# A change to a kernel

A Trainium2 kernel in Tile. Each change is traced through the code before it is run; then its result is given, and at the end why.

## The inputs

From the reference program:

~~~python
D_MODEL = 1024
BATCH = 1
SEQ = 2048
DEPTH = 1
PLE_DIM = 256
EPS = 1e-6
GM_WIDTH = 512
GM_GROUPS = 8
GM_CHUNK = 128
HG_HEADS = 4
HG_KEY = 128
HG_VAL = 128
HG_CHUNK = 64
HG_KW = HG_HEADS * HG_KEY
HG_VW = HG_HEADS * HG_VAL
IN_SPLITS = [GM_WIDTH, GM_WIDTH, HG_KW, HG_KW, HG_VW, HG_VW, D_MODEL, D_MODEL]
IN_COLS = sum(IN_SPLITS)
N_GROUPS = 4
EXP_PER_GROUP = 8
N_EXPERTS = N_GROUPS * EXP_PER_GROUP
TOP_K = 2
D_EXPERT = 512
MOE_BLOCK = 128
kernel_name = "hybrid_gmlp_hgrn2_hmoe_block"
_drawn_inputs = setup_inputs
def setup_inputs(seed: int = 0) -> dict:
    key = jax.random.key(seed)
    ks = jax.random.split(key, 24)
    def nrm(k, shape, scale):
        return jax.random.normal(k, shape, jnp.float32) * scale
    def gain(k, shape):
        return 1.0 + 0.05 * jax.random.normal(k, shape, jnp.float32)
    L = DEPTH
    return {
        "x": nrm(ks[0], (BATCH, SEQ, D_MODEL), 1.0),
        "p": nrm(ks[1], (DEPTH, BATCH, SEQ, PLE_DIM), 1.0),
        "g_mix": gain(ks[2], (L, D_MODEL)),
        "w_in": nrm(ks[3], (L, D_MODEL, IN_COLS), D_MODEL ** -0.5),
        "gm_ln_g": gain(ks[4], (L, GM_WIDTH)),
        "gm_ln_b": nrm(ks[5], (L, GM_WIDTH), 0.02),
        "gm_w_sp": nrm(ks[6], (L, GM_GROUPS, GM_CHUNK, GM_CHUNK), 0.1 * GM_CHUNK ** -0.5),
        "gm_b_sp": gain(ks[7], (L, GM_GROUPS, GM_CHUNK)),
        "w_up_a": nrm(ks[8], (L, GM_WIDTH, D_MODEL), GM_WIDTH ** -0.5),
        "hg_lb_param": gain(ks[9], (L + 1, HG_KW)),
        "hg_norm_g": gain(ks[10], (L, HG_VW)),
        "w_up_b": nrm(ks[11], (L, HG_VW, D_MODEL), HG_VW ** -0.5),
        "w_out": nrm(ks[12], (L, D_MODEL, D_MODEL), D_MODEL ** -0.5),
        "g_ffn": gain(ks[13], (L, D_MODEL)),
        "w_grp": nrm(ks[14], (L, D_MODEL, N_GROUPS), D_MODEL ** -0.5),
        "w_exp": nrm(ks[15], (L, D_MODEL, N_EXPERTS), D_MODEL ** -0.5),
        "w1": nrm(ks[16], (L, N_EXPERTS, D_MODEL, D_EXPERT), D_MODEL ** -0.5),
        "w3": nrm(ks[17], (L, N_EXPERTS, D_MODEL, D_EXPERT), D_MODEL ** -0.5),
        "w2": nrm(ks[18], (L, N_EXPERTS, D_EXPERT, D_MODEL), D_EXPERT ** -0.5),
        "g_ple": gain(ks[19], (L, D_MODEL)),
        "w_pg": nrm(ks[20], (L, D_MODEL, D_MODEL), D_MODEL ** -0.5),
        "w_ple": nrm(ks[21], (L, PLE_DIM, D_MODEL), PLE_DIM ** -0.5),
        "g_final": gain(ks[22], (D_MODEL,)),
    }
def setup_inputs(seed=0):
    import zlib
    import numpy as np
    out = dict(_drawn_inputs(seed))
    spreads = {}
    factors = {'gm_ln_g': 26.176, 'gm_ln_b': 42.9, 'hg_lb_param': 21.832, 'g_ple': 6.708}
    for name, (base, spread) in spreads.items():
        noise = np.random.default_rng([zlib.crc32(name.encode()), seed]).standard_normal(out[name].shape)
        drawn = base * np.exp(spread * noise) if base else spread * noise
        out[name] = __import__('jax').numpy.asarray(drawn.astype(out[name].dtype))
    for name, factor in factors.items():
        out[name] = (out[name] * factor).astype(out[name].dtype)
    return out
~~~

## The kernel

This version passes the check below. Parts that the changes do not touch are left out, as marked.

~~~python
from contextlib import ExitStack
import concourse.bass as bass
import concourse.tile as tile
from concourse import mybir
from concourse._compat import with_exitstack
from concourse.masks import make_identity
F32 = mybir.dt.float32
F32R = mybir.dt.float32r
BF16 = mybir.dt.bfloat16
I32 = mybir.dt.int32
U32 = mybir.dt.uint32
U8 = mybir.dt.uint8
AF = mybir.ActivationFunctionType
OP = mybir.AluOpType
AX = mybir.AxisListType
SYNC = mybir.DependencyInfo(mybir.DependencyClass.Sync, mybir.DependencyReason.DATA)
NOSYNC = mybir.DependencyInfo(mybir.DependencyClass.NoSync, mybir.DependencyReason.DATA)
PSUM = bass.MemoryType.PSUM
DRAM = bass.MemoryType.DRAM
T = 2048
D = 1024
KT = D // 128
NT = T // 128
TB = 512
NB = T // TB
MB = TB // 128
GW = 512
HW = 512
NH = 4
PLE = 256
NG = 4
EPG = 8
NE = 32
DE = 512
EPS = 1e-6
BIG = 1e30
# ... lines 37 to 48 stand in the diff
LASTP = 2
POOLK = 7,
CUTS = 0, 512, 768, 1024
XB = 6
PB = 5
SB = 3
STEPS = "load+30 product+00 add+20 r add+21 r turn+20 product+01 sigmoid-11 squares+20 squares+21 mult-11 r plus-11 r squares-10 squares-11 sigmoid+00 hi+20 hi+21 r r r lo+20 r lo+21 r r mult+00 r plus+00 r store-20"
LAST1 = "product+00 product+01 product+02 sigmoid-11 r r r r r r r r r r r r store-20 mult-11 plus-11 squares-10 squares-11 scale-10 store-10 sigmoid+00 mult+00 plus+00 sigmoid+01 mult+01 plus+01"
LAST2 = "squares-10 gain-10 some-11 part-10 sigmoid-12 mult-12 plus-12 some-12 root-10 ends-10"
PGE = 3
FIRST = "load+00 W3 load+10 load+20 w0 w1 P0 w2 P1 w3 P2 w4 P3 w5 P4 P5 sig P6 add+00 add+01 turn+00 hi+00 lo+00 hi+01 lo+01 P7 w6 w7 product+00 add+10 add+11 turn+10 squares+00 squares+01 squares+10 squares+11 add+20 add+21 both hi+10 lo+10 hi+11 lo+11 product+01 turn+20 sigmoid+00 hi+20 lo+20 hi+21 lo+21 mult+00 plus+00 squares+20 squares+21 load+30 gfin"
POOLG = 3
FILL = "HHHHFFFFFFFFF"
def bcast_rows(ap, n, parts=128):
    return bass.AP(tensor=ap.tensor, offset=ap.offset, ap=[[0, parts], [1, n]])
def token_rows(vec, tv, pgrp):
    vec.tensor_single_scalar(tv, tv, 1, op=OP.arith_shift_right)
    vec.tensor_scalar(tv, tv, 4.0, pgrp, op0=OP.mult, op1=OP.add)
@with_exitstack
def tile_hybrid_block(ctx: ExitStack, tc: tile.TileContext, a, out):
    nc = tc.nc
    vec, act, pool, pe = nc.vector, nc.scalar, nc.gpsimd, nc.tensor
# ... lines 71 to 74 left out
    const = ctx.enter_context(tc.tile_pool(name="const", bufs=1))
    dram = ctx.enter_context(tc.tile_pool(name="dram", bufs=1, space=DRAM))
    h2_d = dram.tile([T * 4, D // 4], F32, name="h2_d")
    tab_d = dram.tile([(T + 128) * NE, 1], I32, name="tab_d")
# ... lines 79 to 83 left out
    def mm():
        return ps_a.tile([128, 512], F32, name="pa")
    def px():
        return ps_b.tile([128, 512], F32, name="pb")
    ident = const.tile([128, 128], F32, name="ident")
# ... lines 89 to 91 left out
    gate = const.tile([128, NT, 2], F32, name="gate")
    counts = const.tile([1, NE], I32, name="counts")
    codes = const.tile([1, NG], I32, name="codes")
    gple = const.tile([128, KT], F32, name="gple")
    pgrp = const.tile([128, 1], F32, name="pgrp")
    plowf = const.tile([128, 1], F32, name="plowf")
    junk = const.tile([128, 512], BF16, name="junk")
    def after(ins, first):
        tc.add_manual_dep(ins.ins, first.ins.name, NOSYNC, reason="order on one engine")
    def in_order(done):
        prev = {}
        for ins in nc.cur_bb.bb.instructions[done:]:
            if ins.engine in prev:
                tc.add_manual_dep(ins, prev[ins.engine].name, NOSYNC, reason="order on one engine")
            prev[ins.engine] = ins
    def rsqrt(y, v, tmp, on_pool=False):
        vec.tensor_scalar(y.bitcast(I32), v.bitcast(I32), -0.5, 1597463007.0, op0=OP.mult, op1=OP.add)
        for _ in range(3):
# ... lines 110 to 118 left out
    def rms_scale(ss, n, pl, on_pool=False):
        rs = pl.tile([128, n], F32, name="rs")
# ... lines 121 to 126 left out
    with ExitStack() as fin, ExitStack() as route_ctx, ExitStack() as moe_ctx:
        mix_ctx = ExitStack()
        t2 = fin.enter_context(tc.tile_pool(name="t2", bufs=1))
        wple = t2.tile([128, 2, D], F32, name="wple")
        pT = t2.tile([128, 2, TB], F32, name="pT")
        pq = route_ctx.enter_context(tc.tile_pool(name="pq", bufs=1))
        mr = route_ctx.enter_context(tc.tile_pool(name="mr", bufs=1))
        rt = route_ctx.enter_context(tc.tile_pool(name="rt", bufs=1))
        sm = route_ctx.enter_context(tc.tile_pool(name="sm", bufs=2))
        wx = route_ctx.enter_context(tc.tile_pool(name="wx", bufs=8))
        r13 = [fin.enter_context(tc.tile_pool(name="r13a", bufs=4, side="right", reuse_waits="tile"))]
        gran = mix_ctx.enter_context(tc.tile_pool(name="gran", bufs=GB, side="right"))
        wraw = mix_ctx.enter_context(tc.tile_pool(name="wraw", bufs=RB, side="right"))
        mc = mix_ctx.enter_context(tc.tile_pool(name="mc", bufs=1, side="right"))
        wk = mix_ctx.enter_context(tc.tile_pool(name="wk", bufs=UB, side="right"))
        C = {}
# ... lines 143 to 148 left out
        def wgran(src, n2, n3):
            raw = wraw.tile([128, n2, n3], F32, name="wraw", tag="wraw")
# ... lines 151 to 161 left out
        def split(src):
            hi = u("hi", F32R)
            act.activation(hi, src, AF.Copy)
            lo = u("lo", F32R)
            vec.tensor_tensor(lo, src, hi.bitcast(F32), op=OP.subtract)
            return hi, lo
        def fm(w, c0, xs):
# ... lines 169 to 171 left out
            for kh in range(n_k // 4):
                hi, lo = wgran(wv[kh][:, :, c0:c0 + 128], 4, 128)
                for k4 in range(4):
                    k = 4 * kh + k4
                    xhi, xlo = xs[k]
# ... lines 177 to 180 left out
        def tm(w, c0, xs, between=None):
# ... lines 182 to 266 left out
            C["gffn"] = gffn = mr.tile([128, D], F32, name="gffn")
# ... lines 268 to 284 left out
            C["before"] = before = mr.tile([128, 128], BF16, name="before")
# ... lines 286 to 315 left out
                    xt = wx.tile([128, TB], F32, name="xt", tag="xt")
# ... lines 317 to 343 left out
            def __init__(self, b, h, it, h_t):
                self.b, self.h, self.it, self.h_t = b, h, it, h_t
                self.hs = slice(h * 128, (h + 1) * 128)
# ... lines 347 to 429 left out
        def gmlp(h_t, ya):
# ... lines 431 to 445 left out
            for m in range(MB):
                st = sm.tile([128, 6], F32, name="st")
# ... lines 448 to 456 left out
            for j in range(4):
                ps = px()
                for m in range(MB):
                    for g in range(2):
                        c0 = (2 * j + g) * 64
                        pe.matmul(ps[64 * g:64 * g + 64, m * 128:(m + 1) * 128], vt[m][:, c0:c0 + 64],
                                  C["wspT"][:, 2 * j + g], start=True, stop=True)
                t1 = u("t1")
# ... lines 465 to 481 left out
        def ple_turn(raw, to):
            for k in range(2):
                pp = px()
                for m in range(MB):
                    pe.transpose(pp[:, m * 128:(m + 1) * 128], raw[:, m, k * 128:(k + 1) * 128], ident)
                vec.tensor_copy(to[:, k], pp)
        def ple_tile(m, turned, o, cols=range(2)):
            for c in cols:
                cs = slice(512 * c, 512 * c + 512)
# ... lines 491 to 494 left out
        def load_x1(b):
            x1 = []
            for m in range(MB):
                r0 = b * TB + m * 128
                hs = []
                for c in range(2):
                    xr = wx.tile([128, TB], F32, name="x1l", tag="xt") if b + 1 == NB else u("x1")
# ... lines 502 to 517 left out
        def column(k, x1, new):
            pt = px()
# ... lines 520 to 527 left out
        def logits(pl, k, part):
# ... lines 529 to 532 left out
            if k:
                pe.matmul(pl[:100], C["wr"][:, k], hi, start=False, stop=k == KT - 1)
        def router(b, x1, ss, pl, k0, new, new_h):
            pl = pl or mm()
            part = None
            for k in range(k0, KT):
                last, part = part, column(k, x1, new)
                if last:
                    logits(pl, k - 1, last)
                if k == KT - 2:
                    rs = rms_scale(ss, MB, sm)
                if k < KT - 1:
                    yield
            logits(pl, KT - 1, part)
            lt = new("lt")
            act.activation(lt[:100], pl[:100], AF.Copy)
            yield
            pt = px().rearrange("p (m c) -> p m c", m=MB)
            for m in range(MB):
                pe.transpose(pt[:, m, 0:100], lt[:100, m * 128:(m + 1) * 128], ident[:100, :100])
            yield from route(b, pt, rs)
# ... lines 554 to 567 stand in the diff
                yield
        def route(b, pt, rs):
            L = rt.tile([128, MB, 36], F32, name="L")
            act.activation(L, pt[:, :, 0:36], AF.Copy)
            vec.tensor_tensor(L, L, pt[:, :, 64:100], op=OP.add)
            gl = L[:, :, 0:NG]
            gm = rt.tile([128, MB], F32, name="gm")
            vec.tensor_reduce(gm, gl, axis=AX.X, op=OP.max)
            gmb = gm[:, :, None].to_broadcast([128, MB, NG])
            gq = rt.tile([128, MB, NG], F32, name="gq")
            vec.tensor_tensor(gq, gl, gmb, op=OP.is_equal)
            vec.tensor_tensor(gq, gq, C["wt4"], op=OP.mult)
            gw = rt.tile([128, MB], F32, name="gw")
            vec.tensor_reduce(gw, gq, axis=AX.X, op=OP.max)
            for m in range(MB):
                vec.tensor_scalar(gq[:, m], C["wt4"][:, m], gw[:, m:m + 1], -BIG, op0=OP.not_equal, op1=OP.mult)
            ep = rt.tile([128, MB, NE], F32, name="ep")
            vec.tensor_tensor(ep.rearrange("p m (g e) -> p m g e", g=NG),
                              L[:, :, NG:].rearrange("p m (g e) -> p m g e", g=NG),
                              gq[:, :, :, None].to_broadcast([128, MB, NG, EPG]), op=OP.add)
# ... lines 588 to 614 left out
            for m in range(MB):
                for j in range(2):
                    sc = pool.indirect_dma_start(
                        out=tab_d, out_offset=bass.IndirectOffsetOnAxis(ap=ad[:, m, j:j + 1], axis=0),
                        in_=C["tokval"][:, b * MB + m, j:j + 1], in_offset=None)
                    for o in scat:
                        tc.declare_no_dep(sc.ins, o.ins, reason="different slots")
                    scat.append(sc)
# ... lines 623 to 625 left out
            vec.tensor_tensor(ge, gl, gmb, op=OP.subtract)
            vec.tensor_tensor(ge, ge, rs[:, :, None].to_broadcast([128, MB, NG]), op=OP.mult)
            act.activation(ge, ge, AF.Exp)
            pg = rt.tile([128, MB], F32, name="pg")
            vec.tensor_reduce(pg, ge, axis=AX.X, op=OP.add)
            vec.reciprocal(pg, pg)
            ed = rt.tile([128, MB], F32, name="ed")
            vec.tensor_tensor(ed, m8[:, :, 1], m8[:, :, 0], op=OP.subtract)
            vec.tensor_tensor(ed, ed, rs, op=OP.mult)
            act.activation(ed, ed, AF.Exp)
            er = rt.tile([128, MB], F32, name="er")
            vec.tensor_scalar(er, ed, 1.0, None, op0=OP.add)
            vec.reciprocal(er, er)
            gs = slice(b * MB, (b + 1) * MB)
            vec.tensor_tensor(gate[:, gs, 0], er, pg, op=OP.mult)
            vec.tensor_tensor(er, er, ed, op=OP.mult)
            vec.tensor_tensor(gate[:, gs, 1], er, pg, op=OP.mult)
# ... lines 643 to 670 stand in the diff
        gmix = mcols("gmix", a["g_mix"][0], KT)
        h_t = build_h(xs)
        pend = None
        for b in range(NB):
            if b == 0:
                setup_hgrn()
            it = [u("it") for _ in range(MB)]
            for cg in range(2):
                ps = tm(w_in, 2048 + 256 * cg, h_t)
                for m in range(MB):
                    act.activation(it[m][:, cg * 256:cg * 256 + 256], ps[m // 2][:, (m % 2) * 256:(m % 2) * 256 + 256],
                                   AF.Copy)
# ... lines 683 to 686 left out
            for step in HGRN.split():
                if step == "G":
# ... lines 689 to 691 left out
                elif step == "R":
                    next(ro, None)
                else:
                    getattr(hd[int(step[-1])], step[:-1])()
            for _ in ro:
# ... lines 697 to 702 left out
            if b + 1 < NB:
                xs = load_x(b + 1)
            else:
                pturn = {1: pT, 2: pq.tile([128, 2, TB], F32, name="pT2"), 3: pT}
                praw = pq.tile([128, MB, PLE], F32, name="praw")
# ... lines 708 to 713 left out
            x1 = load_x1(b)
# ... lines 715 to 722 left out
            parts = []
# ... lines 724 to 733 left out
        last = router(*pend, u, lambda: h_pair())
        for _ in range(EARLY):
            next(last)
        pt = px()
        pe.matmul(pt[:, 0:NE], C["onesb"], C["acc"], start=True, stop=True)
        vec.tensor_copy(counts, pt[0:1, 0:NE])
        code = sm.tile([1, 3, NG], F32, name="code")
        for j, top in enumerate((128.0, 160.0, 192.0)):
            bit = C["bits"][:, j]
# ... lines 743 to 747 left out
        xe = moe_ctx.enter_context(tc.tile_pool(name="xe", bufs=1, side="right", reuse_waits="tile"))
        rw = moe_ctx.enter_context(tc.tile_pool(name="rw", bufs=1, side="right", reuse_waits="tile"))
        rh_ctx = ExitStack()
        rh = rh_ctx.enter_context(tc.tile_pool(name="rh", bufs=4, side="right", reuse_waits="tile"))
        pgraw = []
        def load_pg(k2, behind=None):
            t = r13[0].tile([128, 2, D], F32, name="pgraw", tag="w13")
            ld = nc.sync.dma_start(t, a["w_pg"][0, 256 * k2:256 * k2 + 256].rearrange("(k p) c -> p k c", p=128))
            if behind:
                after(ld, behind)
            pgraw.extend((t[:, 0], t[:, 1]))
        puts = []
        def load_table():
            for P in range(4):
                nc.sync.dma_start(tokidx[32 * P:32 * P + 32].rearrange("i (q e) -> i q e", e=NE),
                                  tab_d[0:192 * NE].rearrange("(q i e) o -> i q (e o)", i=32, e=NE))
            vec.tensor_copy(traw, tokidx)
            token_rows(vec, tokidx, pgrp)
        def gather(g, idx, e=0, step=1):
            for q in range(g.shape[1]):
                at = e + q * step
                ins = pool.indirect_dma_start(out=g[:, q], out_offset=None, in_=h2_d,
                                              in_offset=bass.IndirectOffsetOnAxis(ap=idx[:, at:at + 1], axis=0),
                                              bounds_check=4 * T - 1, oob_is_err=False)
            return ins
        def put(y, idx):
            n = D // y.shape[1]
            st = pool.indirect_dma_start(out=y_d.rearrange("r (q c) -> (r q) c", q=n),
                                         out_offset=bass.IndirectOffsetOnAxis(ap=idx, axis=0),
                                         in_=y, in_offset=None, bounds_check=2 * T * n - 1, oob_is_err=False)
# ... lines 778 to 1059 stand in the diff
        fs = fin.enter_context(tc.tile_pool(name="fs", bufs=4, side="right", reuse_waits="tile"))
        gfin = fs.tile([128, D], F32, name="gfin", bufs=1)
        y_v = y_d.rearrange("(m p j) d -> m p j d", p=128, j=2)
        class Tile:
            def __init__(self, mt):
                self.mt = mt
                self.xt = fp.tile([128, D], F32, name="xt", bufs=XB)
                nc.sync.dma_start(self.xt, x1_d[mt])
                self.yt = fp.tile([128, 2, D], F32, name="yt", bufs=2)
                self.load = nc.sync.dma_start(self.yt, y_v[mt])
                if mt >= MB:
                    self.pt = fp.tile([128, D], F32, name="pt", bufs=PB)
                    nc.sync.dma_start(self.pt, ple_d[mt])
                self.ps, self.sg = [], {}
                ends = CUTS if mt + 1 == NT else (0, 512, D)
                self.cs = [slice(*e) for e in zip(ends, ends[1:])]
                self.ws = [e.stop - e.start for e in self.cs]
            def add(self, j):
                vec.scalar_tensor_tensor(self.xt, self.yt[:, j], gate[:, self.mt, j:j + 1], self.xt,
                                         op0=OP.mult, op1=OP.add)
            def squares(self, c):
                if c == 0:
                    self.ss = fs.tile([128, 4], F32, name="ss", bufs=6)
                act.activation(junk, self.xt[:, 512 * c:512 * c + 512], AF.Square, accum_out=self.ss[:, c:c + 1])
            def some(self, c):
                act.activation(junk[:, 0:self.ws[c]], self.xt[:, self.cs[c]], AF.Square, accum_out=self.ss[:, c:c + 1])
# ... lines 1086 to 1107 left out
            def hi(self, k2):
                act.activation(self.hhi[:, 4 * k2:4 * k2 + 4], self.pp[k2], AF.Copy)
            def lo(self, k2):
                ks = slice(4 * k2, 4 * k2 + 4)
                vec.tensor_tensor(self.hlo[:, ks], self.pp[k2], self.hhi[:, ks].bitcast(F32), op=OP.subtract)
            def product(self, c):
                cs = self.cs[c]
# ... lines 1115 to 1121 left out
            def sigmoid(self, c):
                self.sg[c] = fp.tile([128, 512], F32, name="sg", bufs=SB)[:, 0:self.ws[c]]
# ... lines 1124 to 1132 left out
            def ends(self, n):
                cs = slice(0, 512), slice(512, D)
# ... lines 1135 to 1160 left out
        ts, done, wpg, turn = {}, [], [], None
        def step(mt, word):
# ... lines 1163 to 1187 left out
                    done.append(fp.tile([128, D], F32, name="pt", bufs=PB))
# ... lines 1189 to 1225 left out
~~~

## The check

Each version is built for the chip and then run in the instruction-level simulator with its race detector on. The run must end, and the outputs must be finite and agree with the reference within bounds. A version can fail by a data race, a semaphore race, a deadlock, NaN or inf, wrong values, a read of memory that it has not written, or a refusal by the build. The simulator fills memory that was never written with NaN and refuses most reads of bytes that still belong to an earlier tile. Tile gives a tile its slot at its first write; tiles of one tag take their slots in the order in which the code first writes them, while other ready work may be reordered; a deadlock over slots is found when the kernel is built.

## Change 1, to the kernel above

~~~diff
--- before.py
+++ after.py
@@ -37,12 +37,10 @@
 GB = 7
 RB = 3
 UB = 30
-MHI = 3
-MLO = 3
+SPL = 5
+W2B = 8
 HGRN = "forget0 R query0 R decay0 og0 R og20 forget1 R att0 query1 state0 decay1 og1 read0 R og21 forget2 R R R norm0 att1 query2 decay2 og2 state1 forget3 read1 R norm1 att2 og22 og3 query3 R state2 decay3 R G og23 att3 G read2 G state3 norm2 G read3 norm3"
-ONE = "m1 s2 s3 s4 p0 p1 p2 s5 p3 s6 g0 p4 s7 p5 w0 a0 p6 p7 w1 g1 b0 a1 b1 t0 t1 x0 b2 b3 l0 e0 e1 y0"
-MORE = "m1 s2 s3 s4 p0 p1 p2 s5 p3 s6 q0 q1 g0 h0 p4 s7 p5 w0 p6 j0 a0 p7 w1 w2 q2 q3 g1 h1 b0 w3 b1 a1 t0 j1 c0 c1 t1 x0 b2 c2 b3 c3 l0 e0 e1 y0 z0"
-SLOW = "s0 p0 s1 p1 s2 p2 s3 p3 g0 s4 p4 s5 p5 s6 p6 s7 p7 g1 a0 w0 b0 w1 b1 a1 b2 b3 y0"
+PART = "h2 l2 P0 P1 h3 l3 T G P2 B0 X h4 l4 B1 h5 l5 x B2 h6 l6 y B3 h7 l7 P3 P4 Y v0 u0 P5 v1 u1 P6 H0 L0 P7 H1 L1 S"
 ORDER = [EPG * g + i for i in range(EPG) for g in (0, 1, 3, 2)]
 EARLY = 4
 E0 = 0, 0, 2, 2
@@ -554,14 +552,13 @@
             for m in range(MB):
                 mt = b * MB + m
                 hx = new_h()
-                for P in range(4):
-                    for c in range(2):
-                        pv = lambda t: t.rearrange("p (k P j) -> p P k j", P=4, j=32)[:, P]
-                        o = hx[P // 2][:, (P % 2) * 256 + c * 128:(P % 2) * 256 + c * 128 + 128]
-                        vec.scalar_tensor_tensor(o.rearrange("p (k j) -> p k j", j=32), pv(x1[m][c]),
-                                                 rs[:, m:m + 1], pv(C["gffn"][:, 512 * c:512 * c + 512]),
+                for c in range(2):
+                    for P in range(2):
+                        cs = slice(256 * P, 256 * P + 256)
+                        jk = lambda t: t.rearrange("p (j k) -> p j k", k=KT)
+                        vec.scalar_tensor_tensor(hx[c][:, cs].rearrange("p (k j) -> p j k", k=KT), jk(x1[m][c][:, cs]),
+                                                 rs[:, m:m + 1], jk(C["gffn"][:, 512 * c:512 * c + 512][:, cs]),
                                                  op0=OP.mult, op1=OP.mult)
-                for c in range(2):
                     (nc.sync if b + 1 == NB else pool).dma_start(
                         h2_d[mt * 512:(mt + 1) * 512].rearrange("(t P) c -> t P c", P=4)[:, 2 * c:2 * c + 2],
                         hx[c].rearrange("p (P f) -> p P f", P=2))
@@ -643,28 +640,25 @@
             yield
         def u_pair():
             return [u("hx") for _ in range(2)]
-        def w13_src(e, n, k, nk, fh):
-            w = (a["w1"], a["w3"])[n][0, e]
-            return w.rearrange("(k p) c -> p k c", p=128)[:, k:k + nk, 256 * fh:256 * fh + 256]
         first = []
+        def behind_rows(ld):
+            for ins in first:
+                tc.add_manual_dep(ld.ins, ins.ins.name, SYNC, reason="the rows come first")
         def load_expert(i):
             e = ORDER[i]
-            w13, w2 = {}, {}
-            for fh in range(2):
-                for kh in range(2):
-                    t = r13[i % 2].tile([128, 4, 2, 256], F32, name="w13r", tag="w13")
-                    for n in range(2):
-                        ld = nc.sync.dma_start(t[:, :, n], w13_src(e, n, 4 * kh, 4, fh))
-                        for ins in first if i else ():
-                            tc.add_manual_dep(ld.ins, ins.ins.name, SYNC, reason="the rows come first")
-                    for h in range(2):
-                        w13[4 * fh + 2 * kh + h] = t[:, 2 * h:2 * h + 2]
-                    yield
+            w13, w2 = [], []
+            for t in range(4):
+                raw = r13[i % 2].tile([128, 2, 2, 512], F32, name="w13r", tag="w13")
+                for n in range(2):
+                    w = (a["w1"], a["w3"])[n][0, e].rearrange("(p k) c -> p k c", k=KT)
+                    ld = nc.sync.dma_start(raw[:, n], w[:, 2 * t:2 * t + 2])
+                    if i:
+                        behind_rows(ld)
+                w13.extend((raw[:, :, 0], raw[:, :, 1]))
+                yield
             for k in range(4):
-                w2[k] = rw.tile([128, 1, D], F32, name="w2r", tag="w2", bufs=7)
-                ld = nc.sync.dma_start(w2[k][:, 0], a["w2"][0, e, 128 * k:128 * k + 128])
-                for ins in first:
-                    tc.add_manual_dep(ld.ins, ins.ins.name, SYNC, reason="the rows come first")
+                w2.append(rw.tile([128, D], F32, name="w2r", tag="w2", bufs=W2B))
+                behind_rows(nc.sync.dma_start(w2[k], a["w2"][0, e, 128 * k:128 * k + 128]))
             yield w13, w2
         loading = load_expert(0)
         xs = load_x(0)
@@ -778,282 +772,227 @@
             for o in puts:
                 tc.declare_no_dep(st.ins, o.ins, reason="rows of other assignments")
             puts.append(st)
-        class Block:
-            def __init__(self, xs, w13, w2, idx, early=None, nxt=None):
-                self.xs, self.w13, self.w2, self.idx, self.nxt = xs, w13, w2, idx, nxt
-                self.early = early
-                if early:
-                    self.parts = {0: early[0][:2]}
+        def turn_rows(to, g):
+            vec.transpose(to.rearrange("p k (q i) -> p k q i", i=32), g.rearrange("p q (k j) -> p k q j", j=32))
+        class Expert:
+            def __init__(self, i):
+                self.e = ORDER[i]
+                self.parts = {}
+                self.py = []
+            def fetch(self):
+                self.rows = rows = xe.tile([128, 6, 256], F32, name="rows", tag="rows", bufs=2)
+                if self.e in ORDER[0:2]:
+                    pool.memset(rows, 0.0)
+                return gather(rows, tokidx, self.e, NE)
+            def X(self):
+                self.xr = xe.tile([128, KT, 192], F32, name="xr", tag="xr", bufs=2)
+                turn_rows(self.xr, self.rows)
+            def x(self):
+                self.xhi = xl.tile([128, KT, 128], F32R, name="xhi", tag="xhi", bufs=2)
+                act.activation(self.xhi, self.xr[:, :, 0:128], AF.Copy)
+            def y(self):
+                self.xlo = xl.tile([128, KT, 128], F32R, name="xlo", tag="xlo", bufs=2)
+                vec.tensor_tensor(self.xlo, self.xr[:, :, 0:128], self.xhi.bitcast(F32), op=OP.subtract)
+            def raw(self, k):
+                return self.w13[k] if k < KT else self.w2[k - KT].rearrange("p (n c) -> p n c", n=2)
+            def hi(self, k):
+                t = xe.tile([128, 2, 512], F32R, name="ehi", tag="ehi", bufs=SPL)
+                act.activation(t, self.raw(k), AF.Copy)
+                self.parts[k] = t, None
+            def lo(self, k):
+                hi = self.parts[k][0]
+                t = xe.tile([128, 2, 512], F32R, name="elo", tag="elo", bufs=SPL)
+                vec.tensor_tensor(t, self.raw(k), hi.bitcast(F32), op=OP.subtract)
+                self.parts[k] = hi, t
+            def P(self, k):
+                if k == 0:
+                    self.ph = [mm() for _ in range(2)]
+                hi, lo = self.parts.pop(k)
+                for w, xp in ((hi, self.xhi), (lo, self.xhi), (hi, self.xlo)):
+                    for n in range(2):
+                        pe.matmul(self.ph[n], xp[:, k], w[:, n], start=k == 0 and w is hi and xp is self.xhi,
+                                  stop=k == KT - 1 and xp is self.xlo)
+            def S(self):
+                self.g = xl.tile([128, 512], F32, name="g", tag="g", bufs=1)
+                act.activation(self.g, self.ph[0], AF.Silu)
+                vec.tensor_tensor(self.g, self.ph[1], self.g, op=OP.mult)
+            def T(self):
+                self.pt = px()
+                for j in range(4):
+                    pe.transpose(self.pt[:, 128 * j:128 * j + 128], self.g[:, 128 * j:128 * j + 128], ident)
+            def G(self):
+                self.ghi = xl.tile([128, 256], F32R, name="ghi", tag="ghi", bufs=1)
+                act.activation(self.ghi, self.pt[:, 0:256], AF.Copy)
+                self.glo = xl.tile([128, 256], F32R, name="glo", tag="glo", bufs=1)
+                vec.tensor_tensor(self.glo, self.pt[:, 0:256], self.ghi.bitcast(F32), op=OP.subtract)
+                self.gt = xl.tile([128, 256], F32, name="gt", tag="gt", bufs=1)
+                act.activation(self.gt, self.pt[:, 256:512], AF.Copy)
+            def B(self, k):
+                if k == 0:
+                    self.py = [px() for _ in range(2)]
+                js = slice(128 * (k % 2), 128 * (k % 2) + 128)
+                if k < 2:
+                    hi, lo = self.parts.pop(KT + k)
+                    pairs = [(self.ghi, hi), (self.ghi, lo), (self.glo, hi)]
                 else:
-                    self.parts = {}
-                self.ph, self.gate, self.gt, self.gs, self.py = {}, {}, {}, {}, []
-            def run(self, steps, chain=True):
-                done = len(nc.cur_bb.bb.instructions)
-                self.ws = {int(step[1:]) for step in steps.split() if step[0] == "w"}
-                for step in steps.split():
-                    getattr(self, step[0])(int(step[1:]))
-                if chain:
-                    in_order(done)
-            def s(self, i):
-                self.parts[i] = wsplit(self.w13(i), (2, 2, 256))
-            def w(self, k):
-                self.parts[8 + k] = wsplit(self.w2[k], (1, D))
-            def m(self, i):
-                hi, lo, raw = self.early[i]
-                lo = xe.tile([128, 2, 2, 256], F32R, name="elo", tag="elo", bufs=MLO)
-                vec.tensor_tensor(lo, raw, hi.bitcast(F32), op=OP.subtract)
-                self.parts[i] = hi, lo
-            def t(self, bb):
-                if self.nxt:
-                    g, raw = self.nxt[1][bb]
-                    vec.transpose(raw.rearrange("p k (q i) -> p k q i", i=32), g.rearrange("p q (k j) -> p k q j", j=32))
-            def x(self, bb):
-                if self.nxt:
-                    act.activation(self.nxt[0][0], self.nxt[1][0][1], AF.Copy)
-            def l(self, bb):
-                if self.nxt:
-                    xhi, xlo = self.nxt[0]
-                    vec.tensor_tensor(xlo, self.nxt[1][0][1], xhi.bitcast(F32), op=OP.subtract)
-            def e(self, i):
-                if self.nxt:
-                    hi, lo, raw = self.nxt[2][i]
-                    act.activation(hi, raw, AF.Copy)
-                    if lo is not None:
-                        vec.tensor_tensor(lo, raw, hi.bitcast(F32), op=OP.subtract)
-            def y(self, bb):
-                y = xe.tile([128, D], F32, name="y", tag="y", bufs=3)
-                act.activation(y[:, 0:512], self.py[2 * bb], AF.Copy)
-                vec.tensor_copy(y[:, 512:], self.py[2 * bb + 1])
-                put(y, self.idx[bb])
-            def out(self, bb, c, k, pairs):
-                if 2 * bb + c == len(self.py):
-                    self.py.append(px())
+                    pairs = [(self.gt, self.raw(KT + k))]
                 for i, (g, w) in enumerate(pairs):
-                    pe.matmul(self.py[2 * bb + c], g, w, start=k == 0 and i == 0, stop=k == 3 and i == len(pairs) - 1)
-        class OneBlock(Block):
-            def p(self, i):
-                fh, kp = divmod(i, 4)
-                if kp == 0:
-                    self.ph[fh] = mm()
-                hi, lo = self.parts.pop(i)
-                xhi, xlo = self.xs
-                for w, xp in ((hi, xhi), (hi, xlo), (lo, xhi)):
-                    for j in range(2):
-                        k = 2 * kp + j
-                        pe.matmul(self.ph[fh], xp[:, k], w[:, j].rearrange("p n c -> p (n c)"),
-                                  start=k == 0 and w is hi and xp is xhi, stop=k == KT - 1 and w is lo)
-            def g(self, fh):
-                ph = self.ph.pop(fh)
-                t = xl.tile([128, 256], F32, name="g", tag="g", bufs=3)
-                act.activation(t, ph[:, 0:256], AF.Silu)
-                vec.tensor_tensor(t, ph[:, 256:], t, op=OP.mult)
-                self.gate[fh] = t
-            def a(self, fh):
-                t = self.gate.pop(fh)
-                pt = mm()[:, 0:256]
-                for j in range(2):
-                    pe.transpose(pt[:, 128 * j:128 * j + 128], t[:, 128 * j:128 * j + 128], ident)
-                ks = {2 * fh, 2 * fh + 1}
-                if ks & self.ws:
-                    self.gs[fh] = gsplit(pt)
-                if ks - self.ws:
-                    self.gt[fh] = xl.tile([128, 256], F32, name="g", tag="g", bufs=3)
-                    act.activation(self.gt[fh], pt, AF.Copy)
-            def b(self, k):
-                js = slice(128 * (k % 2), 128 * (k % 2) + 128)
-                cs = [slice(512 * c, 512 * c + 512) for c in range(2)]
+                    for c in range(2):
+                        pe.matmul(self.py[c], g[:, js], w[:, c], start=k == 0 and i == 0, stop=k == 3)
+            def Y(self):
+                y = xe.tile([128, D], F32, name="y", tag="y", bufs=2)
                 for c in range(2):
-                    if k in self.ws:
-                        (gh, gl), (hi, lo) = self.gs[k // 2], self.parts[8 + k]
-                        pairs = [(gh[:, js], hi[:, 0, cs[c]]), (gh[:, js], lo[:, 0, cs[c]]), (gl[:, js], hi[:, 0, cs[c]])]
-                    else:
-                        pairs = [(self.gt[k // 2][:, js], self.w2[k][:, 0, cs[c]])]
-                    self.out(0, c, k, pairs)
-        class MoreThanOne(OneBlock):
-            def __init__(self, more, xmore, *args):
-                super().__init__(*args)
-                self.more, self.xmore, self.tiles = more, xmore, 128 // more
-                self.qh, self.sums, self.st = {}, {}, {}
-            def q(self, i):
-                fh, kq = divmod(i, 2)
-                if kq == 0:
-                    self.qh[fh] = mm()
-                for k in range(4 * kq, 4 * kq + 4):
-                    w = self.w13(4 * fh + k // 2)[:, k % 2].rearrange("p n c -> p (n c)")
-                    o = self.more * (k % self.tiles)
-                    pe.matmul(self.qh[fh][o:o + self.more], self.xmore[:, k, 0:self.more], w,
-                              start=k < self.tiles, stop=k + self.tiles >= KT, skip_group_check=True)
-            def h(self, fh):
-                self.sums[fh] = xl.tile([128, 512], F32, name="sums", tag="sums", bufs=1)
-                act.activation(self.sums[fh], self.qh.pop(fh), AF.Copy)
-            def j(self, fh):
-                t, m = self.sums.pop(fh), self.more
-                pt = mm()[:, 0:4 * m]
-                for c in range(4):
-                    pe.matmul(pt[:, m * c:m * c + m], t[:, 128 * c:128 * c + 128], pick[m], start=True, stop=True)
-                g = xl.tile([128, 128], F32, name="sg", tag="sg", bufs=2)[:, 0:2 * m]
-                act.activation(g, pt[:, 0:2 * m], AF.Silu)
-                vec.tensor_tensor(g, pt[:, 2 * m:], g, op=OP.mult)
-                self.st[fh] = g
-            def c(self, k):
-                m = self.more
-                js = slice(m * (k % 2), m * (k % 2) + m)
-                n = D // self.tiles
-                if k == 0:
-                    self.pz = px()[:, 0:n]
-                for q in range(self.tiles):
-                    pe.matmul(self.pz[m * q:m * q + m], self.st[k // 2][:, js], self.w2[k][:, 0, n * q:n * q + n],
-                              start=k == 0, stop=k == 3, skip_group_check=True)
-            def z(self, bb):
-                y = xe.tile([128, 512], F32, name="yz", tag="yz", bufs=2)[:, 0:D // self.tiles]
-                act.activation(y, self.pz, AF.Copy)
-                put(y, self.idx[1])
+                    act.activation(y[:, 512 * c:512 * c + 512], self.py[c], AF.Copy)
+                put(y, yi[:, self.e:self.e + 1])
+            def some(self, s):
+                pa, pt, pz = px(), px(), px()
+                for k in range(KT):
+                    for q in range(4):
+                        pe.matmul(pa[32 * q:32 * q + 32, 0:256], self.xr[:, k, 128 + 32 * s:160 + 32 * s],
+                                  self.w13[k][:, :, 128 * q:128 * q + 128], start=k == 0, stop=k == KT - 1,
+                                  skip_group_check=True)
+                t = xl.tile([128, 128], F32, name="sg", tag="sg", bufs=2)
+                act.activation(t, pa[:, 0:128], AF.Silu)
+                vec.tensor_tensor(t, pa[:, 128:256], t, op=OP.mult)
+                pe.transpose(pt[:, 0:128], t, ident)
+                st = xl.tile([128, 128], F32, name="st", tag="sg", bufs=2)
+                vec.tensor_copy(st, pt[:, 0:128])
+                for k in range(4):
+                    for q in range(4):
+                        pe.matmul(pz[32 * q:32 * q + 32, 0:256], st[:, 32 * k:32 * k + 32],
+                                  self.w2[k][:, 256 * q:256 * q + 256], start=k == 0, stop=k == 3,
+                                  skip_group_check=True)
+                yz = xl.tile([128, 256], F32, name="yz", tag="yz", bufs=1)
+                act.activation(yz, pz[:, 0:256], AF.Copy)
+                put(yz, ym[s][:, self.e:self.e + 1])
+            def rest(self):
+                e = self.e
+                n = nc.values_load(counts[0:1, e:e + 1], min_val=0, max_val=T)
+                with tc.For_i(192, n, 128) as r:
+                    tv = xe.tile([128, 4], I32, name="tvd", tag="tvd", bufs=1)
+                    for q in range(4):
+                        pool.dma_start(
+                            tv[32 * q:32 * q + 32],
+                            tab_d[bass.ds(r * NE, 128 * NE)].rearrange("(q i e) o -> i e (q o)", q=4, i=32)[:, e])
+                    yv = xe.tile([128, 1], I32, name="yvd", tag="yvd", bufs=1)
+                    for q in range(4):
+                        vec.tensor_copy(yv[32 * q:32 * q + 32], tv[32 * q:32 * q + 32, q:q + 1])
+                    token_rows(vec, tv, pgrp)
+                    gx = xe.tile([128, 4, 256], F32, name="gx", tag="y", bufs=2)
+                    vec.memset(gx, 0.0)
+                    gather(gx, tv)
+                    xt = xe.tile([128, KT, 128], F32, name="xt", tag="y", bufs=2)
+                    turn_rows(xt, gx)
+                    ph = [mm() for _ in range(2)]
+                    for k in range(KT):
+                        for n in range(2):
+                            pe.matmul(ph[n], xt[:, k], self.w13[k][:, n], start=k == 0, stop=k == KT - 1)
+                    t = xl.tile([128, 512], F32, name="rg", tag="yz", bufs=1)
+                    act.activation(t, ph[0], AF.Silu)
+                    vec.tensor_tensor(t, ph[1], t, op=OP.mult)
+                    pt = px()
+                    for j in range(4):
+                        pe.transpose(pt[:, 128 * j:128 * j + 128], t[:, 128 * j:128 * j + 128], ident)
+                    vec.tensor_copy(t, pt)
+                    py = [mm() for _ in range(2)]
+                    for k in range(4):
+                        for c in range(2):
+                            pe.matmul(py[c], t[:, 128 * k:128 * k + 128], self.w2[k][:, 512 * c:512 * c + 512],
+                                      start=k == 0, stop=k == 3)
+                    yr = xe.tile([128, D], F32, name="yr", tag="y", bufs=2)
+                    for c in range(2):
+                        act.activation(yr[:, 512 * c:512 * c + 512], py[c], AF.Copy)
+                    put(yr, yv)
         def ple():
-            n = 0
             for m4 in range(1, NB):
                 if m4 == 3:
                     ple_turn(praw, pturn[3])
                 for m in range(MB):
-                    if n < len(free):
-                        o = free[n].rearrange("p q c -> p (q c)")
-                    else:
-                        o = xe.tile([128, D], F32, name="po", tag="y", bufs=3)
-                    n += 1
+                    o = xe.tile([128, D], F32, name="po", tag="rows", bufs=2)
                     ple_tile(m, pturn[m4], o)
                     nc.sync.dma_start(ple_d[m4 * MB + m], o)
                     yield
-        def wsplit_tiles(shape):
-            return (xe.tile([128, *shape], F32R, name="ehi", tag="ehi", bufs=MHI),
-                    xe.tile([128, *shape], F32R, name="elo", tag="elo", bufs=MLO))
-        def wsplit(raw, shape):
-            hi, lo = wsplit_tiles(shape)
-            act.activation(hi, raw, AF.Copy)
-            vec.tensor_tensor(lo, raw, hi.bitcast(F32), op=OP.subtract)
-            return hi, lo
-        def gsplit(g):
-            ghi = xl.tile([128, 256], F32R, name="ghi", tag="ghi", bufs=2)
-            act.activation(ghi, g, AF.Copy)
-            glo = xl.tile([128, 256], F32R, name="glo", tag="glo", bufs=2)
-            vec.tensor_tensor(glo, g, ghi.bitcast(F32), op=OP.subtract)
-            return ghi, glo
-        def new_xs():
-            return tuple(xl.tile([128, KT, 128], F32R, name=n, tag=n, bufs=2) for n in ("xhi", "xlo"))
-        def fetch(i):
-            e = ORDER[i]
-            rows[i] = [f.pop(0) for f in (free, free2)]
-            g = gather(rows[i][0], tokidx, e, NE)
-            gather(rows[i][1], tokidx, 4 * NE + e, NE)
-            return g
-        def as_x(t):
-            return t.rearrange("p q c -> p (q c)").rearrange("p (k i) -> p k i", i=128)
-        def arrival(i):
-            g0, g1 = rows[i]
-            to = free.pop()
-            free.extend((to, g0))
-            free2.append(g1)
-            early = [(phi[:, 2 * j:2 * j + 2], None if j else plo, nxt[0][j]) for j in range(2)]
-            xmore = xl.tile([128, KT, 64], F32, name="xmore", tag="xmore", bufs=2)
-            return new_xs(), [(g0, as_x(to)), (g1, xmore)], early
         def h_pair():
             t = rh.tile([128, 2, 512], F32, name="hxp", tag="rh")
             return [t[:, 0], t[:, 1]]
-        def h_new(name, dt=F32):
-            return rh.tile([128, 512], dt, name=name, tag="rh")
-        free = [xe.tile([128, 4, 256], F32, name=f"gb{j}") for j in range(3)]
-        free2 = [xe.tile([128, 2, 256], F32, name=f"gs{j}") for j in range(2)]
-        pick = {m: xe.tile([128, m], F32, name=f"pick{m}") for m in (32, 64)}
-        vec.tensor_tensor(pick[64], ident[:, 0:64], ident[:, 64:128], op=OP.add)
-        vec.tensor_tensor(pick[32], pick[64][:, 0:32], pick[64][:, 32:64], op=OP.add)
-        rows = {}
-        phi = xe.tile([128, 4, 2, 256], F32R, name="phi")
-        plo = xe.tile([128, 2, 2, 256], F32R, name="plo")
         fill = ple()
-        for g in free2:
-            pool.memset(g, 0.0)
         yi = xe.tile([128, NE], I32, name="yi")
-        ym = {m: xe.tile([128, NE], I32, name=f"ym{m}") for m in (32, 64)}
+        ym = [xe.tile([128, NE], I32, name=f"ym{j}") for j in range(2)]
         traw, tokidx = (xe.tile([128, 6 * NE], I32, name=n) for n in ("traw", "tokidx"))
         for step in FILL:
             next({"F": fill, "H": last, "E": loading}[step])
+        for _ in fill:
+            pass
         load_table()
-        first.append(fetch(0))
-        fetch(1)
-        nxt = list(loading)[-1]
+        ex = [Expert(i) for i in range(NE)]
+        first.append(ex[0].fetch())
+        ex[1].fetch()
+        ex[0].w13, ex[0].w2 = list(loading)[-1]
         te = traw.rearrange("p (q e) -> p q e", e=NE)
-        vec.tensor_scalar(ym[32], te[:, 4], 4.0, pgrp, op0=OP.mult, op1=OP.add)
+        for j in range(2):
+            vec.tensor_scalar(ym[j], te[:, 4 + j], 4.0, pgrp, op0=OP.mult, op1=OP.add)
         for q in range(4):
             ps = slice(32 * q, 32 * q + 32)
             vec.tensor_copy(yi[ps], te[ps, q])
-            vec.tensor_scalar(ym[64][ps], te[ps, 4 + q % 2], 2.0, float(q // 2), op0=OP.mult, op1=OP.add)
-        for _ in fill:
-            pass
         route_ctx.close()
         rh_ctx.close()
         r13.append(moe_ctx.enter_context(tc.tile_pool(name="r13b", bufs=4, side="right", reuse_waits="tile")))
         xl = moe_ctx.enter_context(tc.tile_pool(name="xl", bufs=1, reuse_waits="tile"))
-        coming = arrival(0)
-        Block(None, None, None, None, nxt=coming).run("t0 t1 x0 l0 e0 e1")
-        first.clear()
         codes_r, loads = [], []
         def load(src, top):
             done = len(nc.cur_bb.bb.instructions)
             n = nc.values_load(src, min_val=0, max_val=top)
             loads.extend(nc.cur_bb.bb.instructions[done:])
             return n
-        for i, e in enumerate(ORDER):
-            w13, w2 = nxt
-            behind = fetch(i + 2) if i + 2 < NE else None
+        done = len(nc.cur_bb.bb.instructions)
+        for k in range(2):
+            ex[0].hi(k)
+            ex[0].lo(k)
+        ex[0].X()
+        ex[0].x()
+        ex[0].y()
+        in_order(done)
+        for i in range(NE + 1):
+            was, now, then = (ex[j] if 0 <= j < NE else None for j in (i - 1, i, i + 1))
             if i == 0:
                 for g in range(NG):
                     codes_r.append(load(codes[0:1, g:g + 1], 8 ** EPG - 1))
-                last = {}
-                for ins in loads:
-                    if ins.engine in last:
-                        tc.add_manual_dep(ins, last[ins.engine].name, NOSYNC, reason="order on one engine")
-                    elif ins.engine == behind.ins.engine:
-                        tc.add_manual_dep(ins, behind.ins.name, NOSYNC, reason="order on one engine")
-                    last[ins.engine] = ins
-            now, coming = coming, None
-            xs = now[0]
-            if i + 1 < NE:
-                nxt = list(load_expert(i + 1))[-1]
-                coming = arrival(i + 1)
-            else:
+            done = len(nc.cur_bb.bb.instructions)
+            if then:
+                then.w13, then.w2 = list(load_expert(i + 1))[-1]
+                if i == 0:
+                    first.clear()
+            elif now:
                 nc.sync.dma_start(gple, a["g_ple"][0].rearrange("(n p) -> p n", p=128))
                 for k2 in range(PGE):
                     load_pg(k2)
-            if i + 1 == NE:
-                praw = free[0].rearrange("p a c -> p (a c)").rearrange("p (m c) -> p m c", m=MB)
+                praw = xe.tile([128, MB, PLE], F32, name="praw0", tag="rows", bufs=2)
                 ple_rows(0, praw)
-            args = xs, w13.get, w2
-            idx = yi[:, e:e + 1]
-            with tc.If((codes_r[e // EPG] & 8 ** (e % EPG)) != 0) as more:
-                with tc.If((codes_r[e // EPG] & 2 * 8 ** (e % EPG)) != 0) as most:
-                    with tc.If((codes_r[e // EPG] & 4 * 8 ** (e % EPG)) != 0) as beyond:
-                        OneBlock(*args, [idx], now[2], coming).run(ONE)
-                        n = nc.values_load(counts[0:1, e:e + 1], min_val=0, max_val=T)
-                        with tc.For_i(128, n, 128) as r:
-                            tv = xe.tile([128, 4], I32, name="tvd", tag="tvd", bufs=1)
-                            for q in range(4):
-                                pool.dma_start(
-                                    tv[32 * q:32 * q + 32],
-                                    tab_d[bass.ds(r * NE, 128 * NE)].rearrange("(q i e) o -> i e (q o)", q=4, i=32)[:, e])
-                            yv = xe.tile([128, 1], I32, name="yvd", tag="yvd", bufs=1)
-                            for q in range(4):
-                                vec.tensor_copy(yv[32 * q:32 * q + 32], tv[32 * q:32 * q + 32, q:q + 1])
-                            token_rows(vec, tv, pgrp)
-                            gx, xr = (xe.tile([128, 4, 256], F32, name=n, tag="y", bufs=3) for n in ("gx", "xr"))
-                            vec.memset(gx, 0.0)
-                            gather(gx, tv)
-                            Block(None, None, None, None, nxt=(xs, [(gx, as_x(xr))], None)).run("t0 x0 l0", False)
-                            OneBlock(*args, [yv]).run(SLOW, False)
-                    with beyond.Else():
-                        MoreThanOne(64, now[1][1][1], *args, [idx, ym[64][:, e:e + 1]], now[2], coming).run(MORE)
-                with most.Else():
-                    MoreThanOne(32, now[1][1][1], *args, [idx, ym[32][:, e:e + 1]], now[2], coming).run(MORE)
-            with more.Else():
-                OneBlock(*args, [idx], now[2], coming).run(ONE)
-        ple_turn(praw, pT)
+            if i + 2 < NE:
+                ex[i + 2].fetch()
+            if now is None:
+                ple_turn(praw, pT)
+            for word in PART.split():
+                name, k = word[0], int(word[1:] or 0)
+                if name in "TGBY":
+                    if was:
+                        getattr(was, name)(*([k] if name == "B" else []))
+                elif name in "HLXxy":
+                    if then:
+                        getattr(then, {"H": "hi", "L": "lo"}.get(name, name))(*([k] if name in "HL" else []))
+                elif now:
+                    if name in "vu":
+                        k += KT
+                    getattr(now, {"h": "hi", "l": "lo", "v": "hi", "u": "lo"}.get(name, name))(*([k] if name != "S" else []))
+            in_order(done)
+            if now:
+                code, bit = codes_r[now.e // EPG], 8 ** (now.e % EPG)
+                with tc.If((code & bit) != 0):
+                    now.some(0)
+                    with tc.If((code & 2 * bit) != 0):
+                        now.some(1)
+                        with tc.If((code & 4 * bit) != 0):
+                            now.rest()
         moe_ctx.close()
         wg_p = fin.enter_context(tc.tile_pool(name="wg_p", bufs=1, side="right", reuse_waits="tile"))
         fp = fin.enter_context(tc.tile_pool(name="fp", bufs=3, side="right", reuse_waits="tile"))
~~~

### Trace

1. Hunks in order.
(a) Constants: `MHI`/`MLO` go, `SPL = 5`, `W2B = 8`, and `PART` replaces `ONE`, `MORE`, `SLOW`.
(b) Rows written to `h2_d` are permuted within 256 columns.
(c) `load_expert`: weights by `(p k)`, four `w13r` tiles, four `w2r` tiles with bufs 8.
(d) `Expert` replaces the block classes, with tags `rows`, `xr`, `xhi`, `xlo`, `ehi`, `elo`, `g`, `ghi`, `glo`, `gt`, `y`, `sg`, `yz`.
(e) `ple` takes its `po` from tag `rows`.
(f) The fixed tiles `gb*`, `gs*`, `pick`, `phi`, `plo` are removed; `ym` becomes a list.
(g) The main loop runs NE+1 times, with conditional tails at 128, 160 and 192.

2. Hunk b: do rows and weights agree on features? `hx[c][:, cs]` viewed `(k j) -> p j k` takes `(j k)` of `x1[m][c][:, cs]`. Row 4t+P therefore holds, at column 32k+j, feature 256P+8j+k, with P counted 0 to 3 over c and the inner P. `turn_rows` swaps i and j inside each 32x32 block, so `xr[32P+j, k, 32q+i]` is feature 8(32P+j)+k, that is 8p+k. The weights use `"(p k) c -> p k c", k=KT`, row 8p+k. They match, for q up to 5 as well.

3. Hunk c: `raw[:, n]` is [128,2,512] and takes `w[:, 2t:2t+2]`; `raw[:, :, 0]` is then [128, n, 512] for k=2t. Expert i+1 writes `r13[(i+1)%2]`, last used by expert i-1, whose `P7`, `some` and `rest` were emitted in the trip before. For `w2r`, eight slots hold experts i-1 and i; the loads of i+1 need the `B2`, `B3` of i-1, which need nothing from those loads. On the sync queue the w13 loads go first, so `H0`, `H1` are not behind the w2 waits.

4. Slots of `ehi`/`elo`, five each, middle trip. At the start v0, v1 (was) and H0, H1 (now) are live: 4. `h2` makes 5. `P0 P1` free two, leaving v0, v1, 2. `h3` makes 4; `P2` leaves 3; `B0` leaves 2; `h4` 3; `B1` 2; `h5 h6 h7` 5. `P3 P4` leave 3; `v0` 4, `P5` 3, `v1` 4, `P6` 3, `H0` 4, `P7` 3, `H1` 4.
Does `h3` depend on `B0`, which depends on `G` later on the same engine? A slot freed by `P0`, earlier in order, is available to it, and slots come from a free pool, so no cycle. In trip 0 there is no `was` and the count is never higher.

5. Accumulation. In `P`, start is true only for hi with xhi at k=0, once per `ph[n]`, each a bank of its own; stop falls at k=7 with `xlo`. In `B`, start is k=0, i=0 for each `py[c]`. For k=2, `gt[:, 0:128]` is hidden columns 256 to 383, which matches `w2[2]`.
In `some`, four quadrants of one bank each start at k=0. The Trainium skill's PSUM page makes the clear per bank and 32-partition quadrant, so interleaving the four groups is safe.

6. Shapes in `some`: `self.w13[k][:, :, 128q:128q+128]` is [128,2,128], moving into `pa[.., 0:256]`. The counts agree at 256; whether the builder wants equal ranks is not printed. `t` is [32q+i, c], hidden 128q+c; after the transpose `st[:, 32k:32k+32]` meets `w2[k]`. `ym[j]` is 4*assignment+q on partition 32q+i, with `n = 4` in `put`. Right.

7. `rest`: `For_i(192, n, 128)` has r at most 1984, ending at 2112 of 2176 table rows. `gx`, `xt`, `yr` share two `y` slots; `gx` is freed by `turn_rows` before `yr` is written. `vec.memset(gx, 0.0)` covers the rows that the gather skips. Closed.

8. Other slots. `xr` bufs 2: `X` of i+1 takes the slot of i-1, whose `some` has ended. `g` bufs 1: `S` of i comes after `T` of i-1. `ghi`, `glo`, `gt` are written once a trip and read by the `B` words of that trip. `py` is released by `Y` before the tails take three `px`. `praw0` at i=31 takes a `rows` slot; `X` of expert 31 was in trip 30.

9. Space: `xe` was about 68.4 KiB in the changed tags (12+12+12+4+12+4+0.4+8+4) and becomes 72; `rw` goes from 28 to 32; `xl` falls from about 30 to 24. The full sum with route pools open cannot be formed.

10. Who writes every byte of `rows` before `X` reads it? `fetch` makes a new tile each time: `rows = xe.tile([128, 6, 256], ..., tag="rows", bufs=2)`, and clears it only under `if self.e in ORDER[0:2]`, experts 0 and 8. `gather` has `bounds_check=4 * T - 1, oob_is_err=False`, so a slot with no token moves nothing.
2048 tokens with TOP_K 2 over 32 experts give 128 assignments on average, against 192 gathered slots, so almost every expert leaves unused slots. What fills an unused table entry stands in left-out lines; but the memset, the bounds check and the zeroed `gx` in `rest` show that unused indices are meant to fall out of bounds.

11. By hand: expert 0 takes slot A, is cleared, gathered and read by the pre-loop `X`. Expert 1 takes slot B, is cleared and gathered, and is read by the `X` of trip 0. In trip 0, `ex[i + 2].fetch()` is for expert index 2, ORDER[2]=24, which is not in `ORDER[0:2]`. Its tile takes slot A from the released tile of expert 0, and with some 128 of 192 slots filled, about a third of its bytes keep expert 0's rows or zeros.
In trip 1, `X` runs `turn_rows(self.xr, self.rows)` over all six q. That reads bytes of the new tile which only the earlier tile wrote.

12. Is that harmless as in the old code? There, gathers went into the fixed tiles `gb*` and `gs*`, each made once, so the leftover bytes were the same tile's own; `free2` was cleared once and the `gb` tiles were filled by `ple` or by a transpose. The fixed tiles are gone here. The leftovers are finite and their results are dropped by `put`'s bounds check, so values would survive. The check, however, refuses a read of bytes that still belong to an earlier tile.

13. Weighing: the index map, split slots, PSUM groups and table bounds hold. The unclosed places are the space sum, the rank of the operand in `some`, and the `rows` tile. The last is met on every schedule once expert index 2 is turned, if a skipped gather row counts as unwritten. Forecast: a refused stale read in `turn_rows`; the remaining doubt is whether the simulator credits the whole destination to the gather.

Verdict before the run: it reads memory that it has not written, or goes out of bounds (chance of passing: 35 in 100).

### Result

The version passed the check.

## Why change 1 passed

A near version was refused by the build:

~~~text
AssertionError: scalar_tensor_tensor: out lowers to [[512, 128], [256, 2], [1, 32], [32, 8]], which has 3 free dimensions of more than one element; the compiler back end takes at most two besides the partition dimension (contiguous dimensions merge: slice or rearrange the operand so that they do, or issue one scalar_tensor_tensor per outer index) (the compiler back end: "ScalarTensorTensor instruction requires 2D or 3D inputs")
  line 1160, in kernel: tile_hybrid_block(tc, aps, o)
  line 685, in tile_hybrid_block: next(ro, None)
  line 558, in router: vec.scalar_tensor_tensor(pkj(hx[c]), pjk(x1[m][c]), rs[:, m:m + 1],
~~~

From that version to this one:

~~~diff
--- before.py
+++ after.py
@@ -553,9 +553,11 @@
                 mt = b * MB + m
                 hx = new_h()
-                pkj = lambda t: t.rearrange("p (P k j) -> p P j k", P=2, k=KT)
-                pjk = lambda t: t.rearrange("p (P j k) -> p P j k", P=2, k=KT)
                 for c in range(2):
-                    vec.scalar_tensor_tensor(pkj(hx[c]), pjk(x1[m][c]), rs[:, m:m + 1],
-                                             pjk(C["gffn"][:, 512 * c:512 * c + 512]), op0=OP.mult, op1=OP.mult)
+                    for P in range(2):
+                        cs = slice(256 * P, 256 * P + 256)
+                        jk = lambda t: t.rearrange("p (j k) -> p j k", k=KT)
+                        vec.scalar_tensor_tensor(hx[c][:, cs].rearrange("p (k j) -> p j k", k=KT), jk(x1[m][c][:, cs]),
+                                                 rs[:, m:m + 1], jk(C["gffn"][:, 512 * c:512 * c + 512][:, cs]),
+                                                 op0=OP.mult, op1=OP.mult)
                     (nc.sync if b + 1 == NB else pool).dma_start(
                         h2_d[mt * 512:(mt + 1) * 512].rearrange("(t P) c -> t P c", P=4)[:, 2 * c:2 * c + 2],
@@ -861,5 +863,5 @@
                                   self.w2[k][:, 256 * q:256 * q + 256], start=k == 0, stop=k == 3,
                                   skip_group_check=True)
-                yz = xl.tile([128, 256], F32, name="yz", tag="yz", bufs=2)
+                yz = xl.tile([128, 256], F32, name="yz", tag="yz", bufs=1)
                 act.activation(yz, pz[:, 0:256], AF.Copy)
                 put(yz, ym[s][:, self.e:self.e + 1])
@@ -886,5 +888,5 @@
                         for n in range(2):
                             pe.matmul(ph[n], xt[:, k], self.w13[k][:, n], start=k == 0, stop=k == KT - 1)
-                    t = xl.tile([128, 512], F32, name="rg", tag="rg", bufs=1)
+                    t = xl.tile([128, 512], F32, name="rg", tag="yz", bufs=1)
                     act.activation(t, ph[0], AF.Silu)
                     vec.tensor_tensor(t, ph[1], t, op=OP.mult)
~~~

The place where it could most easily have broken is the new feature order of the rows. A near version did it with one instruction per `c`, through `"p (P k j) -> p P j k"`. The message lists its output as `[[512, 128], [256, 2], [1, 32], [32, 8]]`: three free dimensions that cannot merge. The rule is in the message: `scalar_tensor_tensor` takes at most two besides the partition dimension.

This version adds `for P in range(2):` and slices `hx[c][:, cs]`, so the output is [128, 32, 8], with steps 1 and 32. Input and gain become [128, 32, 8] over contiguous bytes. The code before the change also looped over `P` and had two free dimensions, k and j.

The values hold: column 32k+j of row 4t+P is feature 256P+8j+k, `turn_rows` puts it at partition 32P+j, and `"(p k) c -> p k c"` gives weight row 8p+k.

The unfilled `rows` entries were not refused. Likely a gather counts as writing all of `out=g[:, q]`. The leftovers are finite: `pool.memset(rows, 0.0)` clears both slots for the first two experts and later bytes are older rows. Each token has its own column or output row, so unused slots cannot spoil used ones; `put` has a bounds check for them.

On a chip. No chip run of this version is shown, and a pass in the simulator leaves that open.

The trace in hindsight. The forecast was wrong. Steps 10 to 13 assumed that a row skipped under `oob_is_err=False` leaves its bytes with the earlier tile. Step 13 named that doubt and still ranked it first. The printed code pointed the other way: the memset on only `ORDER[0:2]`, one per slot of `bufs=2`, fits a design that needs finite leftovers and nothing more, and `out=g[:, q]` names the whole destination on each gather. Step 12 had already found the values harmless. The passing run shows no refusal of that read.

Step 2 checked the feature map and not the operand form; it never counted the free dimensions of `jk` and of the output, which is where the near version was refused. Step 6 left the operand ranks in `some` open; the build accepted them. Step 9's open space sum did not stop the build. The split-slot count of step 4 and the loop bounds of step 7 recount correctly.

To carry over. When a layout change permutes an operand of `scalar_tensor_tensor`, count its unmergeable free dimensions: at most two besides the partition. For a bounds-checked gather into a rotating tag, check that leftover bytes are finite and that their results are dropped, before forecasting a refused read.
